# A change to a kernel

A Trainium2 kernel in Tile. Each change is traced through the code before it is run; then its result is given, and at the end why.

## The inputs

From the reference program:

~~~python
D_MODEL = 1024
BATCH = 1
SEQ = 512
DEPTH = 2
N_A = DEPTH // 2
N_B = DEPTH - N_A
CONV_W = 3
HEAD_DIM = 64
N_HEADS = D_MODEL // HEAD_DIM
N_KV_HEADS = 4
GROUP = N_HEADS // N_KV_HEADS
WINDOW = 128
BLOCK = 128
ROT_DIM = HEAD_DIM // 4
ROPE_THETA = 500000.0
D_FF = ((8 * D_MODEL // 3 + 255) // 256) * 256
EPS = 1e-6
NEG = -1e30
kernel_name = "yoco_shortconv_swa_sink_hybrid"
_drawn_inputs = setup_inputs
def setup_inputs(seed: int = 0) -> dict:
    key = jax.random.key(seed)
    ks = jax.random.split(key, 24)
    f32 = jnp.float32
    D, F = D_MODEL, D_FF
    QD = N_HEADS * HEAD_DIM
    KVD = N_KV_HEADS * HEAD_DIM
    def nrm(k, shape, fan_in):
        return jax.random.normal(k, shape, f32) * (fan_in ** -0.5)
    def gain(k, shape):
        return 1.0 + 0.05 * jax.random.normal(k, shape, f32)
    return {
        "x": jax.random.normal(ks[0], (BATCH, SEQ, D), f32),
        "a_pre_norm": gain(ks[1], (N_A, D)),
        "a_w_in": nrm(ks[2], (N_A, D, 3 * D), D),
        "a_conv_w": nrm(ks[3], (N_A, CONV_W, D), CONV_W),
        "a_w_out": nrm(ks[4], (N_A, D, D), D),
        "a_post_norm": gain(ks[5], (N_A, D)),
        "ffn_pre_norm": gain(ks[6], (DEPTH, D)),
        "ffn_w_gate_up": nrm(ks[7], (DEPTH, D, 2 * F), D),
        "ffn_w_down": nrm(ks[8], (DEPTH, F, D), F),
        "ffn_post_norm": gain(ks[9], (DEPTH, D)),
        "kv_norm": gain(ks[10], (D,)),
        "w_kv": nrm(ks[11], (D, 2 * KVD), D),
        "b_pre_norm": gain(ks[12], (N_B, D)),
        "b_w_q": nrm(ks[13], (N_B, D, QD), D),
        "b_sinks": 0.5 * jax.random.normal(ks[14], (N_B, N_HEADS), f32),
        "b_w_o": nrm(ks[15], (N_B, QD, D), QD),
        "b_post_norm": gain(ks[16], (N_B, D)),
    }
def setup_inputs(seed=0):
    import zlib
    import numpy as np
    out = dict(_drawn_inputs(seed))
    spreads = {}
    factors = {'b_sinks': 5.944}
    for name, (base, spread) in spreads.items():
        noise = np.random.default_rng([zlib.crc32(name.encode()), seed]).standard_normal(out[name].shape)
        drawn = base * np.exp(spread * noise) if base else spread * noise
        out[name] = __import__('jax').numpy.asarray(drawn.astype(out[name].dtype))
    for name, factor in factors.items():
        out[name] = (out[name] * factor).astype(out[name].dtype)
    return out
~~~

## The kernel

This version passes the check below. Parts that the changes do not touch are left out, as marked.

~~~python
from contextlib import ExitStack
import numpy as np
import concourse.bass as bass
import concourse.tile as tile
from concourse import mybir
from concourse._compat import with_exitstack
from concourse.masks import make_identity
F32 = mybir.dt.float32
F32R = mybir.dt.float32r
AF = mybir.ActivationFunctionType
ALU = mybir.AluOpType
PSUM = bass.MemoryType.PSUM
P = 128
D = 1024
S = 512
KT = D // P
F = 2816
NF = F // P
ROUNDS = [(0, 6), (6, 10), (10, 14), (14, 18), (18, 22)]
PLAIN = 2
ADDED = (1, 2, 3, 4, 5, 7)
BEGIN = {
# ... lines 23 to 27 left out
CONV = (
    "c2 u2 b2 c3 u3 b3 c4 u4 b4 c5 u5 P1 P5 b5 P6 P3 c6 P7 P2 u6 P4 b6 w0 c7 u7 w1 b7 w2 w3"
)
LAST = (9, 7, 5, 3)
WARM = 9
LEAD = 2
LINE_LEAD = 3
EARLY_IN, REST_IN = 2, 0
ORDER = (
    "R- T0 g0 S0 O- T1 Q0 M0 Q1 Z0 P0 P1 S1 T2 L0 Q2 L1 G M1 E00 E01 T3 H- Q3 P2 P3 E10 E11 Z1 z0 K W0 L2 L3 A A A N0 W1 W2 N1 W3 g1 z1"
)
STEP = {
    "S": "scores", "M": "maxima", "E": "exponents", "N": "normalise", "T": "turn", "P": "high",
    "L": "low", "W": "weigh", "O": "out", "Q": "project", "R": "rotate", "H": "split",
    "G": "weights", "Z": "project", "z": "out",
}
N_SLOT, N_WIDE, N_RAW, N_W = 43, 14, 7, 4
EARLY = 4
HD = 64
NH = 16
NKV = 4
NB = 4
EPS = 1e-6
G_APRE, G_KV, G_BPRE = 0, 8, 16
G_FPRE = (24, 32)
G_CONV = 40
N_GAIN = 64
B_CONV, B_ATT, B_FFN = 0, 1, (2, 3)
@with_exitstack
# ... lines 57 to 76 left out
):
    nc = tc.nc
    E = mybir.EngineType
    ALL = {E.PE, E.DVE, E.Activation, E.Pool}
    const = ctx.enter_context(tc.tile_pool(name="const", bufs=1))
    big = ctx.enter_context(tc.tile_pool(name="big", bufs=N_SLOT))
    wides = ctx.enter_context(tc.tile_pool(name="wides", bufs=N_WIDE))
    wraw = ctx.enter_context(tc.tile_pool(name="wraw", bufs=N_RAW))
    wsp = ctx.enter_context(tc.tile_pool(name="wsp", bufs=N_W))
    small = ctx.enter_context(tc.tile_pool(name="small", bufs=3))
    hbm = ctx.enter_context(tc.tile_pool(name="hbm", bufs=1, space=bass.MemoryType.DRAM))
    ps_mm = ctx.enter_context(tc.tile_pool(name="ps_mm", bufs=4, space=PSUM))
    ps_sc = ctx.enter_context(tc.tile_pool(name="ps_sc", bufs=2, space=PSUM))
    ps_pt = ctx.enter_context(tc.tile_pool(name="ps_pt", bufs=2, space=PSUM))
    uid = [0]
    def name(s):
        uid[0] += 1
        return f"{s}_{uid[0]}"
    def slot(s, dt=F32, w=S):
        return big.tile([P, w], dt, tag="slot", name=name(s), padded_shape=[P, S])
    def wide(s, dt=F32):
        return wides.tile([P, D], dt, tag="wide", name=name(s))
    def halves(s, dt=F32):
        w = wide(s, dt)
        return w[:, :S], w[:, S:]
    turn = [0]
    def bank(s, pool=None):
        if pool is None:
            pool = (ps_mm, ps_sc, ps_mm, ps_pt)[turn[0] % 4]
            turn[0] += 1
        return pool.tile([P, S], F32, tag="bank", name=name(s))
    gt = const.tile([P, N_GAIN], F32, name="gt")
    ident = const.tile([P, P], F32, name="ident")
    make_identity(nc, ident)
    ones = const.tile([P, P], F32, name="ones")
    nc.vector.memset(ones, 1.0)
    ones_r = const.tile([P, P], F32R, name="ones_r")
    nc.vector.memset(ones_r.bitcast(F32), 1.0)
    mhalf = const.tile([P, 4], F32, name="mhalf")
    nc.vector.memset(mhalf, -0.5)
    mask = const.tile([P, 2 * P], F32, name="mask")
    snk = const.tile([P, NH], F32, name="snk")
    nsnk = const.tile([P, NH], F32, name="nsnk")
    hs = [None] * NB
    kept = [hbm.tile([P, D], F32, name=f"kept{t}") for t in range(NB)]
    def g(col, k):
        return gt[:, col + k : col + k + 1]
    def fetch(src, n=D):
        raw = wraw.tile([P, D], F32, tag="raw", name=name("raw"))
        dst = raw[:, :n]
        if len(src.shape) == 3:
            src, dst = src.rearrange("k p c -> p k c"), dst.rearrange("p (k c) -> p k c", c=S)
        nc.sync.dma_start(dst, src)
        return raw
    class Two:
        def __init__(self, s, dt):
            self.of = [slot(s, dt) for _ in range(2)]
        def __getitem__(self, at):
            h = at[1].start // S
            return self.of[h][:, at[1].start - h * S : at[1].stop - h * S]
    def split_weights(src, raw=None, slots=False):
# ... lines 138 to 147 left out
        hi = wsp.tile([P, D], F32R, tag="whi", name=name("whi"))
        lo = wsp.tile([P, D], F32R, tag="wlo", name=name("wlo"))
        nc.scalar.activation(hi, raw, AF.Copy)
        nc.vector.tensor_tensor(out=lo, in0=raw, in1=hi.bitcast(F32), op=ALU.subtract)
        return hi, lo
    def mm3(out, whi, wlo, xhi, xlo, start, stop, **kw):
        nc.tensor.matmul(out, whi, xlo, start=start, stop=False, **kw)
        nc.tensor.matmul(out, whi, xhi, start=False, stop=False, **kw)
        nc.tensor.matmul(out, wlo, xhi, start=False, stop=stop, **kw)
    def project(ps, w, x, c0=0, c1=S):
        whi, wlo = w
        for k in range(KT):
            kk = slice(k * P, (k + 1) * P)
            mm3(ps[:, c0:c1], whi[:, kk], wlo[:, kk], x[k][0][:, c0:c1], x[k][1][:, c0:c1],
                k == 0, k == KT - 1)
    def unit(ps, t, ws, x, ks, n, k0=0, c0=0, c1=S):
        tk = slice(t * P, (t + 1) * P)
        for k in ks:
            w = ws[k // 2]
            kk = slice((k % 2) * S + c0, (k % 2) * S + c1)
            mm3(ps, x[k0 + k][0][:, tk], x[k0 + k][1][:, tk], w[0][:, kk], w[1][:, kk],
                k == 0, k == n - 1)
    xt = [halves("xt") for _ in range(KT // 2)]
    xt = [xt[k // 2][k % 2] for k in range(KT)]
    first = [wraw.tile([P, D], F32, tag="raw", name=name("raw")) for _ in range(3)]
    def piece(queue, i, c0, c1):
        queue.dma_start(first[i][:, c0:c1], w_in[0, i, :, c0:c1])
# ... lines 175 to 188 left out
    nc.sync.dma_start(xt[6], xT[6])
    nc.sync.dma_start(xt[7], xT[7])
    later = [fetch(w_in[1, t]) for t in range(min(3, N_RAW - 3))]
    class Update:
        def __init__(self, mix, gain, gpres):
            self.mix, self.gpres, self.gain = mix, gpres, gain
            self.s, self.v, self.r = (
                small.tile([P, n], F32, tag=tag, name=name(tag))
                for tag, n in (("us", 12), ("uv", 8), ("ur", 8))
            )
            self.x = [[None] * KT for _ in gpres]
            self.xn, self.banks, self.parts = {}, {}, {}
            self.leaves = False
        def load(self, queue=nc.sync):
            self.G, self.junk = wide("G"), wide("junk")
            queue.dma_start(self.G, behind[self.gain].partition_broadcast(P))
        def take(self, t, half, ps):
            m = self.mix[t][:, half * S : (half + 1) * S]
            nc.vector.tensor_tensor(out=m, in0=ps, in1=m, op=ALU.add)
        def square_mix(self, t, half):
            m = self.mix[t][:, half * S : (half + 1) * S]
            i = 2 * t + half
            nc.scalar.activation(self.junk[:, :S], m, AF.Square, scale=1 / 32,
                                 accum_out=self.s[:, i : i + 1])
        def take_quarter(self, t, c, ps):
            m = self.mix[t][:, S + c : S + c + 256]
            i = 2 * t
            if c:
                nc.vector.tensor_scalar(out=self.s[:, i : i + 1], in0=self.s[:, i : i + 1],
                                        scalar1=self.s[:, 8:9], scalar2=EPS, op0=ALU.add,
                                        op1=ALU.add)
            nc.vector.tensor_tensor(out=m, in0=ps[:, :256], in1=m, op=ALU.add)
            if not c:
                nc.scalar.activation(self.junk[:, S : S + 256], m, AF.Square, scale=1 / 32,
                                     accum_out=self.s[:, 8:9])
                return
            nc.vector.tensor_tensor_reduce(out=self.junk[:, S : S + 256], in0=m, in1=m,
                                           scale=1 / D, scalar=self.s[:, i : i + 1],
                                           op0=ALU.mult, op1=ALU.add,
                                           accum_out=self.v[:, t : t + 1])
            nc.gpsimd.tensor_tensor(out=self.r[:, t : t + 1], in0=self.v[:, t : t + 1],
                                    in1=mhalf[:, :1], op=ALU.pow)
        def scale(self, t, half):
            c = slice(half * S, (half + 1) * S)
            m = self.mix[t][:, c]
            nc.vector.tensor_tensor(out=m, in0=m, in1=self.G[:, c], op=ALU.mult)
        def mean(self, t):
            nc.vector.tensor_scalar(
                out=self.v[:, t : t + 1], in0=self.s[:, 2 * t : 2 * t + 1],
                scalar1=self.s[:, 2 * t + 1 : 2 * t + 2], scalar2=EPS, op0=ALU.add, op1=ALU.add,
            )
            nc.gpsimd.tensor_tensor(out=self.r[:, t : t + 1], in0=self.v[:, t : t + 1],
                                    in1=mhalf[:, :1], op=ALU.pow)
        def update(self, t, c0=0, c1=D):
            c = slice(c0, c1)
            nc.vector.scalar_tensor_tensor(
                out=hs[t][:, c], in0=self.mix[t][:, c], scalar=self.r[:, t : t + 1],
                in1=hs[t][:, c], op0=ALU.mult, op1=ALU.add,
            )
            if self.leaves:
                nc.sync.dma_start(kept[t], hs[t])
        def square(self, t):
            nc.scalar.activation(self.junk, hs[t], AF.Square, scale=1 / 32,
                                 accum_out=self.s[:, 8 + t : 9 + t])
        def mean2(self, t):
            i = 4 + t
            nc.vector.tensor_scalar(
                out=self.v[:, i : i + 1], in0=self.s[:, 8 + t : 9 + t], scalar1=EPS,
                scalar2=None, op0=ALU.add,
            )
            nc.gpsimd.tensor_tensor(out=self.r[:, i : i + 1], in0=self.v[:, i : i + 1],
                                    in1=mhalf[:, :1], op=ALU.pow)
        def norm(self, t):
            self.xn[t] = wide("xn")
            nc.scalar.activation(self.xn[t], hs[t], AF.Copy, scale=self.r[:, 4 + t : 5 + t])
        def turn(self, b, ts):
            hf = ts[0] // 2
            if (b, hf) not in self.banks:
                self.banks[b, hf] = bank("xt", (ps_pt, ps_sc)[b % 2])
            ps = self.banks[b, hf]
            for f in (b, b + 4):
                for t in ts:
                    c = (f // 4) * 256 + (t % 2) * P
                    nc.tensor.transpose(ps[:, c : c + P], self.xn[t][:, f * P : (f + 1) * P],
                                        ident)
        def split(self, n, f, hf):
            if self.x[n][f] is None:
                self.x[n][f] = (slot("xhi", F32R), slot("xlo", F32R))
            hi, lo = self.x[n][f]
            c = slice(hf * 256, (hf + 1) * 256)
            src = self.banks[f % 4, hf][:, (f // 4) * 256 : (f // 4 + 1) * 256]
            nc.scalar.activation(hi[:, c], src, AF.Copy, scale=g(self.gpres[n], f))
            nc.vector.scalar_tensor_tensor(
                out=lo[:, c], in0=src, scalar=g(self.gpres[n], f), in1=hi[:, c].bitcast(F32),
                op0=ALU.mult, op1=ALU.subtract,
            )
        def keep(self, b, hf, vector=False):
            for i in range(2):
                if (i, hf, b // 2) not in self.parts:
                    self.parts[i, hf, b // 2] = slot("part")
                out = self.parts[i, hf, b // 2][:, (b % 2) * 256 : (b % 2 + 1) * 256]
                src = self.banks[b, hf][:, i * 256 : (i + 1) * 256]
                gain = g(self.gpres[0], b + 4 * i)
                if vector:
                    nc.vector.tensor_scalar(out=out, in0=src, scalar1=gain, scalar2=None,
                                            op0=ALU.mult)
                else:
                    nc.scalar.activation(out, src, AF.Copy, scale=gain)
        def factors(self):
            x = self.x[0]
            made = {p: [] for p in range(1, 8)}
            for p, k0, c in ((1, 0, 0), (2, 4, 0), (3, 4, 256)):
                made[p] = [[a[:, c : c + 256] for a in x[k0 + k]] for k in range(4)]
            for j in range(2):
                q11, q21, q12, q22 = (self.parts[i, hf, j] for hf in range(2) for i in range(2))
                nc.vector.tensor_tensor(out=q11, in0=q11, in1=q12, op=ALU.subtract)
                nc.vector.tensor_tensor(out=q12, in0=q22, in1=q12, op=ALU.subtract)
                nc.vector.scalar_tensor_tensor(out=q22, in0=q22, scalar=-1.0, in1=q11,
                                               op0=ALU.mult, op1=ALU.subtract)
                nc.vector.scalar_tensor_tensor(out=q21, in0=q22, scalar=-1.0, in1=q21,
                                               op0=ALU.mult, op1=ALU.subtract)
                for p, q in ((6, q22), (5, q11), (7, q12), (4, q21)):
                    two = wide("xt", F32R)
                    hi, lo = two[:, :S], two[:, S:]
                    two = two.rearrange("p (i c) -> p i c", i=2)
                    nc.scalar.activation(hi, q, AF.Copy)
                    nc.vector.tensor_tensor(out=lo, in0=q, in1=hi.bitcast(F32),
                                            op=ALU.subtract)
                    made[p] += [[hi[:, c : c + 256], lo[:, c : c + 256], two[:, :, c : c + 256]]
                                for c in (0, 256)]
            return made
    class Ahead:
        def __init__(self, srcs):
            self.srcs, self.raws, self.ready = list(srcs), [], []
            self.fetch(2)
        def fetch(self, n):
            for _ in range(n):
                if self.srcs:
                    self.raws.append(fetch(self.srcs.pop(0)))
        def slots(self):
            self.ready.append(split_weights(None, self.raws.pop(0), True))
            self.fetch(1)
        def hi(self):
            raw = self.raws.pop(0)
            hi = wsp.tile([P, D], F32R, tag="whi", name=name("whi"))
            lo = wsp.tile([P, D], F32R, tag="wlo", name=name("wlo"))
            nc.scalar.activation(hi, raw, AF.Copy)
            self.begun = raw, hi, lo
        def lo(self):
            raw, hi, lo = self.begun
            nc.vector.tensor_tensor(out=lo, in0=raw, in1=hi.bitcast(F32), op=ALU.subtract)
            self.ready.append((hi, lo))
            self.fetch(1)
        def one(self):
            self.hi()
            self.lo()
    class Raw:
        def __init__(self, *srcs):
            self.srcs = srcs
            self.widths = [s.shape[0] * S if len(s.shape) == 3 else D for s in srcs]
            self.n = sum(self.widths)
        def fetch(self):
            self.tile, c = wraw.tile([P, D], F32, tag="raw", name=name("raw")), 0
            for src, n in zip(self.srcs, self.widths):
                dst = self.tile[:, c : c + n]
                if len(src.shape) == 3:
                    src, dst = (src.rearrange("k p c -> p k c"),
                                dst.rearrange("p (k c) -> p k c", c=S))
                nc.sync.dma_start(dst, src)
                c += n
    class Job:
        alone = slots = False
        begun = None
        def __init__(self, raws, run, then=None, make=None):
            self.raws, self.run, self.then, self.make = raws, run, then, make
        def add(self):
            if self.make:
                raw = self.raws[0].tile
                nc.vector.tensor_tensor(out=raw, in0=raw, in1=self.raws[1].tile, op=ALU.add)
        def prepare(self):
# ... lines 369 to 375 left out
            hi = wsp.tile([P, D], F32R, tag="whi", name=name("whi"))
            lo = wsp.tile([P, D], F32R, tag="wlo", name=name("wlo"))
# ... lines 378 to 389 left out
        def prepare(j):
            if 0 <= j < len(jobs):
                jobs[j].prepare()
            while n[0] < len(raws) and (n[0] < N_RAW or raws[n[0] - N_RAW].last <= j):
                raws[n[0]].fetch()
                n[0] += 1
            if j + 1 < len(jobs):
                jobs[j + 1].add()
# ... lines 398 to 410 left out
    class Sums:
        def __init__(self, blocks, shape, every=True):
            self.blocks = blocks
            n = 4 if every else 2
            self.sums = [hbm.tile(shape, F32, name=name("hsum")) for _ in range(n)]
            a, b, c, d = blocks
            ab, ac, *rest = self.sums
            self.steps = [[(ab, a, None), (ac, a, None)], [(ab, b, ALU.add), (ac, c, ALU.add)]]
            if every:
                abc, abcd = rest
                self.steps[0] += [(abc, c, None), (abcd, d, None)]
                self.steps += [[(abc, ab, ALU.add)], [(abcd, abc, ALU.add)]]
        def step(self):
            issues.extend(self.steps.pop(0))
    issues = []
    def issue(n, behind=None):
        for dst, src, op in issues[:n]:
# ... lines 428 to 434 left out
            if behind is not None:
                tc.add_manual_dep(
# ... lines 437 to 450 left out
    def sum_on(at):
        issue(len(issues))
        if at in BEGIN:
            summing.append(sums_of[BEGIN[at]])
        for x in summing:
            x.step()
        summing[:] = [x for x in summing if x.steps]
    def pair_sums(gr, to):
# ... lines 459 to 461 left out
        s1, s2, s3, s4 = (p[:, c : c + 256].rearrange("p (r c) -> p r c", r=2)
                          for p in sums for c in (0, 256))
        e = slot("a11", F32R)
        h, lo = (e[:, c : c + 256].rearrange("p (r c) -> p r c", r=2) for c in (0, 256))
        t = [(e[:, :256], e[:, 256:])]
        to.append(t)
        def first():
            nc.scalar.activation(h, a11, AF.Copy)
            nc.vector.tensor_tensor(out=lo, in0=a11, in1=h.bitcast(F32), op=ALU.subtract)
        def add(p, q, u, v, w):
            nc.vector.tensor_tensor(out=p, in0=u, in1=v, op=ALU.subtract)
            nc.vector.scalar_tensor_tensor(out=q, in0=p if w is a11 else s2, scalar=-1.0,
                                           in1=w, op0=ALU.mult, op1=ALU.subtract)
        def split(src):
            hi, lo = slot("ahi", F32R), slot("alo", F32R)
            nc.scalar.activation(hi, src, AF.Copy)
            nc.vector.tensor_tensor(out=lo, in0=src, in1=hi.bitcast(F32), op=ALU.subtract)
            t.append((hi, lo))
        parts = [first, lambda: add(s1, s2, a22, a21, a11), lambda: add(s3, s4, a11, a21, a12)]
        return parts + [lambda src=src: split(src) for src in (*sums, gr[:, S:])]
    def left(t, p, r):
        n, c, step = {1: (0, 0, 1), 5: (1, 0, 1), 6: (1, 2, 1), 7: (2, 0, 1), 3: (2, 2, 1),
                      2: (3, 0, 2), 4: (3, 1, 2)}[p]
        c += step * r
        return [x[:, c * P : (c + 1) * P] for x in t[n]]
    def seven(acts, n, mix, first):
        banks, left_of = {}, {p: n for p in range(1, 8)}
        chain = {1: "X", 6: "X", 7: "X", 4: "X", 5: "Z", 3: "Z", 2: "Y"}
        pools = {"X": ps_mm, "Y": ps_pt, "Z": ps_sc}
        into = {1: (0, 0), 2: (0, 0), 6: (0, 1), 3: (0, 1), 5: (1, 1), 7: (1, 1), 4: (1, 0)}
        begun = set()
        def product(p, ks, hi, lo):
            bs = chain[p]
            opened = bs not in banks
            if opened:
                banks[bs] = [bank("p" + bs.lower(), pools[bs]) for _ in range(2)]
            for n, k in enumerate(ks):
                kk = slice(n * S, (n + 1) * S)
                left_of[p] -= 1
                for r in range(2):
                    ah, al = left(acts[k], p, r)
                    mm3(banks[bs][r], ah, al, hi[:, kk], lo[:, kk], opened and n == 0,
                        left_of[p] == 0 and p in (4, 3, 2), skip_group_check=True)
            if left_of[p]:
                return
            i, half = into[p]
            for r in range(2):
                t = 2 * r + i
                if mix[t] is None:
                    mix[t] = wide("mix")
                m = mix[t][:, half * S : (half + 1) * S]
                if first and (t, half) not in begun:
                    begun.add((t, half))
                    nc.scalar.activation(m, banks[bs][r], AF.Copy, scale=1.0 - 2 * half)
                else:
                    nc.vector.tensor_tensor(out=m, in0=m, in1=banks[bs][r],
                                            op=ALU.subtract if half else ALU.add)
        return product
    xs = [(slot("xhi", F32R), slot("xlo", F32R)) for _ in range(KT)]
    rows = slot("rrow")
    cols = small.tile([P, 4], F32, tag="cols", name=name("cols"))
    ws = [[wsp.tile([P, D], F32R, tag=tag, name=name(tag)) for tag in ("whi", "wlo")]
          for _ in range(3)]
    begun = [[bank("pcub", ps_mm if 3 * f + i < 4 else ps_sc) for i in range(3)]
             for f in range(2)]
    sums = small.tile([P, 4], F32, tag="sums", name=name("sums"))
    squares = wide("squares")
    def square(b):
        nc.scalar.activation(squares, hs[b], AF.Square, scale=1 / 32,
                             accum_out=sums[:, b : b + 1])
    with tc.manual_schedule(engines=ALL):
        warm = small.tile([P, 1], F32, tag="warm", name=name("warm"))
        nc.scalar.activation(warm, ones[:, 0:1], AF.Copy)
        idle = bank("idle", ps_pt)
        for _ in range(WARM):
            nc.tensor.matmul(idle[:, :P], ones, ones, start=True, stop=True)
        def first_hi(i, c0, c1):
            nc.scalar.activation(ws[i][0][:, c0:c1], first[i][:, c0:c1], AF.Copy)
        def first_lo(i, c0, c1):
            nc.vector.tensor_tensor(out=ws[i][1][:, c0:c1], in0=first[i][:, c0:c1],
                                    in1=ws[i][0][:, c0:c1].bitcast(F32), op=ALU.subtract)
        def token_hi(k):
            nc.scalar.activation(xs[k][0], xt[k], AF.Copy, scale=g(G_APRE, k))
        def token_lo(k):
            nc.vector.scalar_tensor_tensor(
                out=xs[k][1], in0=xt[k], scalar=g(G_APRE, k), in1=xs[k][0].bitcast(F32),
                op0=ALU.mult, op1=ALU.subtract,
            )
        FIRST = {0: [(0, 0, P), (0, P, 384)], 1: [(0, 384, 768)], 2: [(0, 768, D), (1, 0, S)],
                 4: [(1, S, D)], 5: [(2, 0, S)], 6: [(2, S, D)]}
        for k in range(KT):
# ... lines 553 to 559 left out
            for i in range(3):
                for t in range(3):
                    n = 3 * k + t
                    whi, wlo = (w[:, n % KT * P : (n % KT + 1) * P] for w in ws[n // KT])
                    nc.tensor.matmul(begun[0][t], (whi, wlo, whi)[i], xs[k][i == 2],
                                     start=k == i == 0, stop=k == KT - 1 and i == 2)
        later += [fetch(w_in[1, t]) for t in range(len(later), 3)]
        for b in range(NB):
            hs[b] = wide("h")
            nc.sync.dma_start(hs[b], x[b])
        nc.sync.dma_start(mask, tables[:, 2 * S :])
# ... lines 571 to 576 left out
        square(3)
        project(begun[1][0], ws[0], xs)
        v = small.tile([P, 4], F32, tag="v", name=name("v"))
        nc.vector.tensor_scalar(out=v, in0=sums, scalar1=EPS, scalar2=None, op0=ALU.add)
# ... lines 581 to 594 left out
    both = []
# ... lines 596 to 606 left out
        def first(pc):
            nc.vector.tensor_tensor(out=cr, in0=pc, in1=rows, op=ALU.mult)
        def second(pu):
            nc.vector.tensor_tensor(out=ur, in0=pu, in1=rows, op=ALU.mult)
            eng.tensor_tensor(out=cu, in0=cr, in1=ur, op=ALU.mult)
        def taps():
            nc.vector.tensor_scalar(out=t, in0=cu, scalar1=g(G_CONV, 16 + f), scalar2=None,
                                    op0=ALU.mult)
            for lag, tap in ((1, 1), (2, 0)):
                nc.vector.scalar_tensor_tensor(
                    out=t[:, lag:], in0=cu[:, : S - lag], scalar=g(G_CONV, 8 * tap + f),
                    in1=t[:, lag:], op0=ALU.mult, op1=ALU.add,
                )
        def third(pb):
            nc.vector.tensor_tensor(out=br, in0=pb, in1=rows, op=ALU.mult)
            eng.tensor_tensor(out=y, in0=t, in1=br, op=ALU.mult)
        def split():
            hi, lo = slot("yhi", F32R), slot("ylo", F32R)
            nc.scalar.activation(hi, y, AF.Copy)
            nc.vector.tensor_tensor(out=lo, in0=y, in1=hi.bitcast(F32), op=ALU.subtract)
            ys.append((hi, lo))
        def end():
            if f >= KT // 2:
                return [split, lambda: res.load(nc.scalar)] if f == KT - 2 else [split]
            if f % 2 == 0:
                return []
            p = pair_sums(both[-1], acts)
            return [lambda i=i: (p[i](), p[i + 1]()) for i in (0, 2, 4)]
# ... lines 635 to 637 left out
        def run(i):
            def products(job):
                if i == 0:
                    steps_of.extend(conv(f))
                pss.append(bank("pcub", pools[i]))
                project(pss[i], job.w, xs)
            return products
# ... lines 645 to 667 left out
        def late():
            parts = []
            for f in range(2):
                first, second, taps, third, end = conv(f)
                first(begun[f][0])
                second(begun[f][1])
                parts += [taps, lambda third=third, f=f: third(begun[f][2])]
                sum_on(f"c{f}")
                issue(len(issues))
            return parts + end()
        product = seven(acts, 2, mix_c, True)
        b11, b12, b22, b21 = (Raw(w_ob[b]) for b in range(4))
        line = {
            f"P{p}": Job(raws, lambda job, p=p: product(p, range(2), *job.w), None, len(raws) > 1)
            for p, *raws in ((1, b11), (5, b11, b12), (6, b11, b22), (3, b22), (7, b12, b22),
                             (2, b21), (4, b11, b21))
        }
        pools = {"p": ps_pt, "m": ps_mm, "s": ps_sc}
        for f, of in zip(range(2, KT), ("ppm", "mmm", "ssp", "mmp", "mms", "spm")):
# ... lines 687 to 693 left out
    def tile_done(res, t, square=True):
        if t > 0:
            res.mean2(t - 1)
        res.scale(t, 0)
        res.mean(t)
        if t > 0:
            res.norm(t - 1)
        res.scale(t, 1)
        res.update(t)
        if square:
            res.square(t)
    def close(ws, x, k0, res, ahead, then=None, each=2):
        n = len(x) - k0
        def part(ps, t, half, ks):
            unit(ps, t, ws[len(ws) // 2 * half :], x, ks, n, k0)
# ... lines 709 to 740 left out
        def some(i):
            for n, *f in pieces[i]:
                if n == "keep":
                    res.keep(f[0], 0, f[1])
                elif n == "weights":
                    ahead.slots()
                else:
                    res.split(n, f[0], 0)
# ... lines 749 to 761 left out
    def project_first(pss, ws, x, then):
        for hf in range(2):
            c = slice(hf * 256, (hf + 1) * 256)
            for ks in ((0, 1), *((k,) for k in range(2, KT))):
                for ps, (whi, wlo) in zip(pss, ws):
                    for k in ks:
                        kk = slice(k * P, (k + 1) * P)
                        mm3(ps[:, c], whi[:, kk], wlo[:, kk],
                            x[k][0][:, c], x[k][1][:, c], k == 0, k == KT - 1)
                for k in ks:
                    then(hf, k)
    def first_weights(l):
        return ([w_gu[l, f, j] for f in range(2) for j in range(2)]
                + [w_gb[l, 0, b] for b in range(2)])
# ... lines 776 to 779 left out
        def sums_on():
            sum_on("o1")
            issue(len(issues))
        close(ws, ys, 0, res, ahead, sums_on)
    def ffn(l, before, ahead, gain, gpres, following):
        xs = before.x[0]
        pair = []
        def gate_pair(pg, pu):
            if not pair:
                pair.append(wide("gr"))
            j = len(pair) - 1
            pair.append(None)
# ... lines 792 to 799 left out
        def gate_jobs(q, factors, out, to, then):
# ... lines 801 to 811 left out
            if q == 0:
                pools = {"X": ps_sc, "Y": ps_pt, "Z": ps_mm}
                raws[1], raws[2] = [], []
                split = {1: ahead.ready[4], 2: ahead.ready[5]}
            banks, kept = {}, []
            def tiles(a):
                return a.rearrange("p (e c) -> p e c", e=2)
            def take(p):
                x, y, z = (banks.get(c) for c in "XYZ")
                st, u, gr = kept
                g0, g1 = (gr.rearrange("p (e h c) -> p e h c", e=2, h=2)[:, :, h]
                          for h in range(2))
                def add(out, a, b):
                    nc.vector.tensor_tensor(out=out, in0=a, in1=b, op=ALU.add)
                if p == 2:
                    add(g0, tiles(y), tiles(st))
                elif p == 5:
                    nc.scalar.activation(u, z, AF.Copy)
                elif p == 3:
                    add(g1, tiles(z), tiles(st))
                else:
                    for e in range(2):
                        a, b = x[e][:, :256], x[e][:, 256:]
                        ste, ue = (v[:, e * 256 : (e + 1) * 256] for v in (st, u))
                        if p == 7:
                            add(ue, a, ue)
                            add(ue, b, ue)
                            continue
                        nc.scalar.activation(ste, a, AF.Copy)
                        if p != 1:
                            add(ste, b, ste)
                if p == 4:
                    for g, m in ((g0, st), (g1, u)):
                        nc.vector.scalar_tensor_tensor(out=g, in0=tiles(m), scalar=-1.0, in1=g,
                                                       op0=ALU.mult, op1=ALU.mult)
            def run(p):
                def products(job):
                    if not kept:
                        kept.extend([slot("st"), slot("st"), wide("gr")])
                    whi, wlo = split[p] if p in split else job.w
                    c = chain[p]
                    opened = c not in banks
                    if opened:
                        banks[c] = ([bank("gx", pools[c]) for _ in range(2)] if c == "X"
                                    else bank("g" + c.lower(), pools[c]))
                    steps = [(e, k, slice(e * S + k * P, e * S + (k + 1) * P))
                             for e in range(2) for k in range(4)]
                    kw = {"skip_group_check": True}
                    if c == "X" and len(factors[p][0]) == 3:
                        for e, k, kk in steps:
                            nc.tensor.matmul(banks[c][e], whi[:, kk], factors[p][k][2],
                                             start=opened and k == 0, stop=False, **kw)
                        for e, k, kk in steps:
                            nc.tensor.matmul(banks[c][e][:, :256], wlo[:, kk], factors[p][k][0],
                                             start=False, stop=k == 3 and p == 4, **kw)
                    else:
                        for e, k, kk in steps:
                            out = (banks[c][e][:, :256] if c == "X"
                                   else banks[c][:, e * 256 : (e + 1) * 256])
                            mm3(out, whi[:, kk], wlo[:, kk], *factors[p][k][:2],
                                opened and k == 0 and (c == "X" or e == 0),
                                e == 1 and k == 3 and p in (2, 3), **kw)
                    take(p)
                return products
            def gate():
                nc.scalar.activation(kept[2], kept[2], AF.Silu)
            def end():
                late = out(kept[2], to)
                then()
                return late
            return [Job(raws[p], run(p), {3: gate, 4: end}.get(p), len(raws[p]) > 1)
                    for p in (1, 2, 6, 5, 7, 3, 4)]
        def pair_acts(gr, to):
            for c in (0, S):
                hi, lo = slot("ahi", F32R), slot("alo", F32R)
                nc.scalar.activation(hi, gr[:, c : c + S], AF.Copy)
                nc.vector.tensor_tensor(out=lo, in0=gr[:, c : c + S], in1=hi.bitcast(F32),
                                        op=ALU.subtract)
                to.append((hi, lo))
# ... lines 891 to 902 left out
            def run(parts):
                def products(job):
                    at = 0
                    for p, c in parts:
                        product(p, cs[c], *(w[:, at : at + S * len(cs[c])] for w in job.w))
                        at += S * len(cs[c])
                return products
# ... lines 910 to 918 left out
        with tc.manual_schedule(engines=ALL):
# ... lines 920 to 923 left out
            def then(hf, k):
                if hf == 0 and k in (5, 6):
                    for b in ((0, 1), (2, 3))[k - 5]:
                        before.turn(b, (2,))
                if hf == 0 and k == 6:
                    for b in range(4):
                        before.turn(b, (3,))
# ... lines 931 to 940 left out
            def late():
                parts = [gate_pair(*pss[i : i + 2]) for i in (0, 2)][1]
                sum_on(f"{l}f1")
                return parts
# ... lines 945 to 960 left out
            def weights(half, j):
                return w_dn[l, half : 4 - half : 3 - 2 * half, f0 // 2 + j]
# ... lines 963 to 1015 left out
    def values(j, k):
        w = wv[k // 4]
        kk = slice((k % 4) * 256, (k % 4 + 1) * 256)
        tk = slice(j * P, (j + 1) * P)
        mm3(pv[j], xkv[k][0][:, tk], xkv[k][1][:, tk], w[0][:, kk], w[1][:, kk],
            k == 0 and j % 2 == 0, k == KT - 1 and j % 2 == 1, skip_group_check=True)
# ... lines 1022 to 1025 left out
    def rope(ps, eng):
        sh = slot("sh")
        nc.vector.stream_shuffle(sh, ps, swap)
        a = slot("ra")
        nc.vector.tensor_tensor(out=a, in0=ps, in1=ctab, op=ALU.mult)
        eng.tensor_tensor(out=sh, in0=sh, in1=stab, op=ALU.mult)
        eng.tensor_tensor(out=a, in0=a, in1=sh, op=ALU.add)
        return a
    def rope_split(a, eng):
        hi, lo = slot("rhi", F32R), slot("rlo", F32R)
        nc.scalar.activation(hi, a, AF.Copy)
        eng.tensor_tensor(out=lo, in0=a, in1=hi.bitcast(F32), op=ALU.subtract)
        return hi, lo
    class Queries:
        def __init__(self, t):
            self.t = t
            self.ps = None
        def weights(self):
            self.w = split_weights(w_q[self.t])
        def project(self, part):
            if part == 0:
                self.ps = bank("pq", ps_pt if self.t < 2 else ps_mm)
            whi, wlo = self.w
            for k in (2 * part, 2 * part + 1):
                kk = slice(k * P, (k + 1) * P)
                mm3(self.ps, whi[:, kk], wlo[:, kk], *xq[k], k == 0, k == KT - 1)
        def rotate(self, eng=nc.gpsimd):
            self.rot = rope(self.ps, eng)
        def split(self, eng=nc.gpsimd):
            self.hi, self.lo = rope_split(self.rot, eng)
    class Heads:
        def __init__(self, t):
            self.t = t
            self.pss, self.pe, self.nm, self.sums, self.turned = {}, {}, {}, {}, {}
        def spans(self, half):
            return [(i, slice(i * 256, i * 256 + (P if half == i == 0 else 256)))
                    for i in range(2)]
# ... lines 1063 to 1076 left out
        def maxima(self, half):
            pss = self.pss[half]
            nm = small.tile([P, 2, 2], F32, tag="nm", name=name("nm"))
# ... lines 1080 to 1090 left out
        def exponents(self, half, i):
            pe, nm = self.pe[half], self.nm[half]
            if i == 0:
                se = small.tile([P, 2, 2], F32, tag="se", name=name("se"))
                rs = small.tile([P, 2, 2], F32, tag="rs", name=name("rs"))
# ... lines 1096 to 1107 left out
        def normalise(self, half):
            se, rs = self.sums[half]
            pe = self.pe[half]
            nc.vector.tensor_tensor(out=se, in0=se, in1=rs, op=ALU.add)
            rd = small.tile([P, 2, 2], F32, tag="rd", name=name("rd"))
            nc.vector.reciprocal(out=rd, in_=se)
            for i, cc in self.spans(half):
                for e in range(2):
                    nc.vector.tensor_scalar(
                        out=pe[e][:, cc], in0=pe[e][:, cc], scalar1=rd[:, e, i : i + 1],
                        scalar2=None, op0=ALU.mult,
                    )
        def turn(self, j):
            pt = bank("pt", ps_pt)
            nq = 2 if j < NB - 1 else 1
            for e in range(2):
                for typ in range(nq):
                    n = j + typ
                    c = (n % 2) * 256 + (P if typ == 0 and n > 0 else 0)
                    nc.tensor.transpose(
                        pt[:, (e * nq + typ) * P : (e * nq + typ + 1) * P],
                        self.pe[n // 2][e][:, c : c + P], ident,
                    )
            if nq == 2:
                phi, plo = slot("phi", F32R), slot("plo", F32R)
                self.turned[j] = phi, plo, pt, phi, plo
            else:
                view = [p.rearrange("p (e c) -> p e c", e=2)[:, :, P:] for p in last_p]
                self.turned[j] = *last_p, pt[:, :256].rearrange("p (e c) -> p e c", e=2), *view
        def high(self, j):
            _, _, pt, phi, plo = self.turned[j]
            nc.scalar.activation(phi, pt, AF.Copy)
        def low(self, j):
            _, _, pt, phi, plo = self.turned[j]
            nc.vector.tensor_tensor(out=plo, in0=pt, in1=phi.bitcast(F32), op=ALU.subtract)
        def weigh(self, j):
            if j == 0:
                self.po = bank("po", ps_mm)
            hk = 2 * (self.t // 4)
            phi, plo = self.turned[j][:2]
            q = min(j, NB - 2) * P
            for e in range(2):
                vc = slice((2 * hk + e) * HD, (2 * hk + 2 + e) * HD)
                pc = slice(e * 256, (e + 1) * 256)
                mm3(self.po[:, q : q + 256], vt[j][0][:, vc], vt[j][1][:, vc],
                    phi[:, pc], plo[:, pc], j == 0 and e == 0, j == NB - 1 and e == 1,
                    skip_group_check=True)
        def out(self):
            hi, lo = slot("ohi", F32R), slot("olo", F32R)
            nc.scalar.activation(hi, self.po, AF.Copy)
            nc.vector.tensor_tensor(out=lo, in0=self.po, in1=hi.bitcast(F32), op=ALU.subtract)
            at.append((hi, lo))
    class Early:
        def __init__(self, u):
            self.half, self.t = u // NB, u % NB
        def project(self):
            self.ps = bank("pe", ps_mm)
            unit(self.ps, self.t, early_w[2 * self.half :], at, range(EARLY), EARLY)
        def out(self):
            if self.half == 0:
                mix_o[self.t] = wide("mixo")
            nc.scalar.activation(mix_o[self.t][:, self.half * S : (self.half + 1) * S], self.ps,
                                 AF.Copy)
# ... lines 1171 to 1175 left out
    at = []
    with tc.manual_schedule(engines=ALL):
        last_tile(res, [[(0, 4)], [(0, 5)], [], [(0, 6), (0, 7), (1, 0), (1, 1)],
                        [(1, f) for f in (4, 5, 2, 3, 6, 7)]])
        for hf in range(2):
            c = slice(hf * 256, (hf + 1) * 256)
            for k in range(KT):
                kk = slice(k * P, (k + 1) * P)
                for ps, (whi, wlo) in zip(pk, wk):
                    mm3(ps[:, c], whi[:, kk], wlo[:, kk], xkv[k][0][:, c], xkv[k][1][:, c],
                        k == 0, k == KT - 1)
                values(2 * hf, k)
                values(2 * hf + 1, k)
                if hf == 0 and k >= 6:
                    for b in (2 * k - 12, 2 * k - 11):
                        res.turn(b, (2, 3))
# ... lines 1192 to 1195 left out
            if hf == 0:
# ... lines 1197 to 1200 left out
                qs[0].w, qs[1].w = ahead.ready[4:]
        vt = [halves("vt", F32R) for _ in range(NB)]
        for pair in vt:
            for v in pair:
                nc.gpsimd.memset(v.bitcast(F32), 0.0)
        last_p = [slot("lp", F32R) for i in range(2)]
        for p in last_p:
            nc.gpsimd.memset(p.bitcast(F32), 0.0)
# ... lines 1209 to 1279 left out
    def cols(v):
        return np.asarray(v).reshape(KT, P).T
    def stationary(w, n):
        w = np.asarray(w)
        k = w.shape[0] // P
        return w.reshape(k, P, n, P).transpose(2, 1, 0, 3).reshape(n, P, k * P)
# ... lines 1286 to 1288 left out
    def moving(w):
        w = np.asarray(w)
        return w.reshape(-1, 2, P, 2, S).transpose(3, 0, 2, 1, 4).reshape(2, -1, P, 2 * S)
    def blocks(w):
        w = np.asarray(w).reshape(-1, 2, P, 2, S).transpose(1, 3, 0, 2, 4)
        return np.stack([w[0, 0], w[0, 1], w[1, 1], w[1, 0]])
# ... lines 1295 to 1339 left out
def kernel(**inputs):
# ... lines 1341 to 1344 left out
    for n, a in _lay_out(**inputs).items():
        arrays[f"in_{n}_dram"] = a
        args.append(nc.dram_tensor(f"in_{n}_dram", a.shape, mybir.dt.from_np(a.dtype),
                                   kind="ExternalInput").ap())
    args.append(nc.dram_tensor("out_0_dram", (NB, P, D), F32, kind="ExternalOutput").ap())
# ... lines 1350 to 1354 left out
~~~

## The check

Each version is built for the chip and then run in the instruction-level simulator with its race detector on. The run must end, and the outputs must be finite and agree with the reference within bounds. A version can fail by a data race, a semaphore race, a deadlock, NaN or inf, wrong values, a read of memory that it has not written, or a refusal by the build. The simulator fills memory that was never written with NaN and refuses most reads of bytes that still belong to an earlier tile. Tile gives a tile its slot at its first write; tiles of one tag take their slots in the order in which the code first writes them, while other ready work may be reordered; a deadlock over slots is found when the kernel is built. The race detector takes semaphore waits and drains, with what follows from them, as order. Queue order serves between TensorE's matmuls and transposes, except in the row-tile case below; on another engine it does not order a compute instruction's write after an earlier compute instruction's read, whatever the distance. It also counts as data races, when nothing orders them, two engines on one PSUM bank and 32-partition quadrant, reads included; two matmuls from different row tiles of one tiling mode into one bank and quadrant; and two Pool instructions in which different Q7 cores both read or both write the same 16 partitions, the cores being counted from each operand's start partition. A wait on an engine's compute instruction covers its earlier compute instructions. Most reads of SBUF or PSUM bytes last written under another tensor's name are refused, padding included.

## Change 1, to the kernel above

~~~diff
--- before.py
+++ after.py
@@ -41,7 +41,8 @@
     "L": "low", "W": "weigh", "O": "out", "Q": "project", "R": "rotate", "H": "split",
     "G": "weights", "Z": "project", "z": "out",
 }
-N_SLOT, N_WIDE, N_RAW, N_W = 43, 14, 7, 4
+N_SLOT, N_WIDE, N_RAW, N_W = 35, 18, 7, 4
+BOTH = 4
 EARLY = 4
 HD = 64
 NH = 16
@@ -198,6 +199,7 @@
             )
             self.x = [[None] * KT for _ in gpres]
             self.xn, self.banks, self.parts = {}, {}, {}
+            self.both = [None] * KT
             self.leaves = False
         def load(self, queue=nc.sync):
             self.G, self.junk = wide("G"), wide("junk")
@@ -272,6 +274,10 @@
                     nc.tensor.transpose(ps[:, c : c + P], self.xn[t][:, f * P : (f + 1) * P],
                                         ident)
         def split(self, n, f, hf):
+            if self.x[n][f] is None and n == 0 and f < BOTH:
+                two = wide("xhl", F32R)
+                self.x[n][f] = two[:, :S], two[:, S:]
+                self.both[f] = two.rearrange("p (i c) -> p i c", i=2)
             if self.x[n][f] is None:
                 self.x[n][f] = (slot("xhi", F32R), slot("xlo", F32R))
             hi, lo = self.x[n][f]
@@ -298,7 +304,9 @@
             x = self.x[0]
             made = {p: [] for p in range(1, 8)}
             for p, k0, c in ((1, 0, 0), (2, 4, 0), (3, 4, 256)):
-                made[p] = [[a[:, c : c + 256] for a in x[k0 + k]] for k in range(4)]
+                made[p] = [[a[:, c : c + 256] for a in x[k0 + k]]
+                           + [two[:, :, c : c + 256] for two in self.both[k0 + k :][:1] if two]
+                           for k in range(4)]
             for j in range(2):
                 q11, q21, q12, q22 = (self.parts[i, hf, j] for hf in range(2) for i in range(2))
                 nc.vector.tensor_tensor(out=q11, in0=q11, in1=q12, op=ALU.subtract)
@@ -517,7 +525,8 @@
                     nc.vector.tensor_tensor(out=m, in0=m, in1=banks[bs][r],
                                             op=ALU.subtract if half else ALU.add)
         return product
-    xs = [(slot("xhi", F32R), slot("xlo", F32R)) for _ in range(KT)]
+    xs = [halves("xhl", F32R) if k < BOTH else (slot("xhi", F32R), slot("xlo", F32R))
+          for k in range(KT)]
     rows = slot("rrow")
     cols = small.tile([P, 4], F32, tag="cols", name=name("cols"))
     ws = [[wsp.tile([P, D], F32R, tag=tag, name=name(tag)) for tag in ("whi", "wlo")]
@@ -838,8 +847,7 @@
                             add(ue, b, ue)
                             continue
                         nc.scalar.activation(ste, a, AF.Copy)
-                        if p != 1:
-                            add(ste, b, ste)
+                        add(ste, b, ste)
                 if p == 4:
                     for g, m in ((g0, st), (g1, u)):
                         nc.vector.scalar_tensor_tensor(out=g, in0=tiles(m), scalar=-1.0, in1=g,
@@ -857,7 +865,7 @@
                     steps = [(e, k, slice(e * S + k * P, e * S + (k + 1) * P))
                              for e in range(2) for k in range(4)]
                     kw = {"skip_group_check": True}
-                    if c == "X" and len(factors[p][0]) == 3:
+                    if c == "X":
                         for e, k, kk in steps:
                             nc.tensor.matmul(banks[c][e], whi[:, kk], factors[p][k][2],
                                              start=opened and k == 0, stop=False, **kw)
@@ -866,10 +874,8 @@
                                              start=False, stop=k == 3 and p == 4, **kw)
                     else:
                         for e, k, kk in steps:
-                            out = (banks[c][e][:, :256] if c == "X"
-                                   else banks[c][:, e * 256 : (e + 1) * 256])
-                            mm3(out, whi[:, kk], wlo[:, kk], *factors[p][k][:2],
-                                opened and k == 0 and (c == "X" or e == 0),
+                            mm3(banks[c][:, e * 256 : (e + 1) * 256], whi[:, kk], wlo[:, kk],
+                                *factors[p][k][:2], opened and e == k == 0,
                                 e == 1 and k == 3 and p in (2, 3), **kw)
                     take(p)
                 return products
~~~

### Trace

1. Hunks in order.
   - Pools: `N_SLOT` 43→35 (tag `slot`, 2 KiB each), `N_WIDE` 14→18 (tag `wide`, 4 KiB each), new `BOTH = 4`.
   - `Update.__init__`: new list `self.both`.
   - `Update.split`: for n == 0 and f < 4, hi and lo become halves of one `wide("xhl")`.
   - `factors`: product 1 gains a third operand, a [P, 2, 256] view.
   - Conv inputs `xs`: k < 4 come from `halves`.
   - `take`: p == 1 now also adds columns 256: of the X bank.
   - `run`: every X product takes the double-width matmul. The `else` branch serves only Y and Z.

2. Space. Before, 43·2 + 14·4 = 142 KiB. After, 35·2 + 18·4 = 142 KiB. The other pools are unchanged, so the byte total is the same. Capacity in bytes is settled, but not how many tiles of each tag can be live together.

3. Third operand, product 1. For k = 0, `self.both[0:][:1]` is `[view 0]`; for k = 3 it is `[view 3]`. Products 2 and 3 have k0 = 4, and `both[4..7]` stay None, so their entries have length 2 and they take the `else` branch with `[:2]`. Is index [2] present for all of 1, 6, 7 and 4? The factor loop gives three entries to 6, 5, 7 and 4, and the new code gives them to 1. The assignment of chain letters in `gate_jobs` is left out, but the names in `take` (2: y, 5 and 3: z, the rest: x) agree with this.

4. Arithmetic of product 1. `two[:, :, 0:256]` is hi columns 0..255 followed by lo columns 0..255. The first matmul puts whi·hi in bank columns 0..255 and whi·lo in 256..511, 512 fp32 in all, which is one bank. The second adds wlo·hi into `[:256]`. `take` copies a, then adds b. That is the same three terms as `mm3`.
   Does the start flag spoil anything? e = 0, k = 0 clears bank X[0] and e = 1, k = 0 clears X[1]. The wlo loop runs afterwards with start=False, so those bits are already set. The Trainium skill's PSUM page says a write without the first flag adds where the bit is set, which is what is needed here. Columns 256.. are written before `take` reads b. Values hold.

5. Later X products. In the old code product 1 wrote only columns 0..255, and product 6 then overwrote cleared bits in columns 256..511. Now product 6 accumulates onto product 1's lo part. Is that consistent with `take`? For products 6 and 4, `take` copies a, which holds the running sum, and adds b, which now holds the running lo sum. So st is the cumulative X, as before. For 7, `ue` gains a and b, again the full running X. The total U1 = P1 + P6 always needed P1's lo term; it used to sit in a and now sits in b, and every reader adds both. No value is lost.

6. Y and Z start flag: `opened and e == k == 0` parses as e == k and k == 0. The old condition, for c not X, was `opened and k == 0 and e == 0`. These are identical.

7. New tiles: who writes them before a read? `split` writes hi[:, c] and lo[:, c] for hf 0 and hf 1. The view for c = 0 needs only hf = 0, and both halves lie in the same tile name. In the conv part, `token_hi` and `token_lo` write `xs[k][0]` and `xs[k][1]` whole, and project reads slices of them. `halves` returns two 2-D slices, and `.bitcast(F32)` on slices of this sort was already used on `hi` in `factors`. These close.

8. Wide demand. At the start: xt 4, xhl 4, hs 4, squares 1, which is 13 of 18. In the feed-forward part: factors make 2·4 = 8, plus mix 4, plus gr, plus xhl 4. The xhl addition matches the +4.

9. Slot demand. The feed-forward part and the conv part each hold one n == 0 set of inputs, so they lose 8 slots and need 8 fewer. Does the attention part also need 8 fewer? Its queries read `*xq[k]`, the second normalised set (`gpres` index 1). The condition `n == 0 and f < BOTH` leaves that set at 8 pairs, 16 slots. The set that moved to wides, xkv, is read by the K and V projections and is dead afterwards. So here the pool shrinks by 8 while the live slot set does not.

10. Count by hand in the heads loop. `ORDER` has `R- T0 g0 S0 O- T1 Q0 ... P0 P1 S1 T2 L0 Q2 ... H- Q3`. Rotation of the next tile comes before the projection steps, so the projected tile appears to be t+2 at step t; the driver of this order is left out.
    - First trip, t = 0: xq 16, rotated K (two 128-row tiles, hi and lo, by `rope_split`) 4, `last_p` 2, current query hi/lo 2, next query's `sh`/`ra` 2, one phi/plo 2. That is 28 and fits.
    - Middle, t = 4: `at` holds heads 0..2 after `O-`, 6 more. That is 34, one below the limit, before a second phi/plo pair.
    - t = 5, the last trip that projects a query (tile 7): `at` holds 0..3, 8 slots. 28 + 8 = 36, above 35 and below the old 43.
    If the lead were one tile, the last projection would meet even more `at` pairs.

11. Can something be freed to break this? xq tiles are released only after the last query projection. `at` pairs are read by `Early` and the output projection, after the heads that produced them. `last_p` is needed to the end of the heads. The rotation or phi/plo writes then wait for a slot. On TensorE, `T2` comes before `Q2` and `Q3`, and `turn` takes a `ps_pt` bank, of which there are two. `T0` and `T1` hold them until `high` and `low` have read them, and those need phi and plo slots. So Q2 and Q3 sit behind T2, T2 behind a bank, the bank behind phi/plo, and these behind a slot that xq would free after Q3. That is a cycle, and `tc.manual_schedule` appears to fix the engine orders.

12. Later in the same part, `Early` reads `early_w[2 * self.half :]` with `EARLY` = 4, so each half uses two weights, four in all. Their preparation is left out. If they use the `Two` form (4 slots per weight), they take 16 slots beside `at` at 14, K 4 and `last_p` 2. That is 36, again over 35. This part is likely but unseen.

13. Correction to step 10: the tables `ctab` and `stab` and the pe tiles are allocated in lines left out and were not counted, so 36 is a lower figure on that side. The schedule driver is also unseen, so the exact trip may differ.

14. Weighing. The matmul, PSUM and view changes hold. The rebalance is sound only where the moved inputs are alive. In the attention part the slot pool loses 8 with no matching reduction, and the printed lines already demand more than 35. The forecast is a slot cycle in the heads loop, found when the kernel is built. No value fault or race is expected earlier.

Verdict before the run: it deadlocks (chance of passing: 14 in 100).

### Result

The version deadlocked.

~~~text
DeadlockException: Deadlock detected!
Tile raw_1311_7081 (needed by I-7082, InstDMACopy from kernel.py::130) is waiting for a slot of tag 'raw' of pool 'wraw' (bufs=7); all of that tag's slots are held by raw_1158_6392, raw_1174_6480, raw_1199_6589, raw_1225_6710, raw_1246_6790, raw_1266_6890, raw_1291_6981.
Tile pt_1155_6377 (needed by I-6378, InstMatmult from kernel.py::1133) is waiting for a slot of tag 'bank' of pool 'ps_pt' (bufs=2); all of that tag's slots are held by pt_1136_6303, pt_1146_6334.
Tile plo_1138_6309 (needed by I-6384, InstTensorTensor from kernel.py::1148) is waiting for a slot of tag 'slot' of pool 'big' (bufs=35); all of that tag's slots are held by ctab_942_5216, lp_982_5547, lp_983_5548, ohi_1063_5958, ohi_1104_6145, ohi_1144_6330, olo_1064_5959, olo_1105_6146, olo_1145_6331, phi_1137_6308, phi_1147_6339, ra_1135_6296, rhi_1092_6072, rlo_1093_6073, s_1122_6214, s_1123_6215, s_1151_6349, s_1152_6350, stab_943_5217, xhi_953_5249, xhi_955_5253, xhi_958_5259, xhi_960_5263, xhi_962_5267, xhi_964_5271, xhi_966_5275, xhi_968_5279, xlo_954_5250, xlo_956_5254, xlo_959_5260,  [cut]
If the tiles on a line above must be live at the same time, raise bufs= for their tag or give some of them another tag.
  line 1356, in kernel: with tile.TileContext(nc) as tc:
~~~

## Trying a fix

Steps 9 to 11 found it: the last message line shows plo_1138 refused by 35 held slots, with xhi and xlo from xq among them before the cut, while pt_1155 waits on bufs=2. The clause n == 0 leaves xq at 16 slots; its first four pairs need wides.

~~~diff
--- before.py
+++ after.py
@@ -275,5 +275,5 @@
                                         ident)
         def split(self, n, f, hf):
-            if self.x[n][f] is None and n == 0 and f < BOTH:
+            if self.x[n][f] is None and f < BOTH:
                 two = wide("xhl", F32R)
                 self.x[n][f] = two[:, :S], two[:, S:]
~~~

Moving four xq pairs returns 8 slots to the heads loop, matching the cut from 43 to 35, and uses the 4 added wides once xkv is dead. The risk is the handover: xkv and xq then hold 8 of 18 wides beside xn, h, mix, G and junk. About 15 seem live there, since earlier mix and h tiles have gone, but left-out lines decide the order. The overwritten both entries should be unread, because factors serves feed-forward inputs. Chance of passing: 74 in 100.

The patched version deadlocked.

~~~text
DeadlockException: Deadlock detected!
Tile olo_1274_6922 (needed by I-6924, InstTensorTensor from kernel.py::1164) is waiting for a slot of tag 'slot' of pool 'big' (bufs=35); all of that tag's slots are held by lp_978_5543, lp_979_5544, ohi_1059_5954, ohi_1100_6141, ohi_1140_6326, ohi_1180_6510, ohi_1228_6730, ohi_1273_6921, olo_1060_5955, olo_1101_6142, olo_1141_6327, olo_1181_6511, olo_1229_6731, rhi_1088_6068, rhi_1253_6814, rlo_1089_6069, rlo_1254_6815, s_1248_6797, s_1249_6798, whi_1196_6587, whi_1197_6588, whi_1222_6708, whi_1223_6709, whi_1243_6788, whi_1244_6789, whi_1263_6888, whi_1264_6889, wlo_1198_6589, wlo_1199_6590, [cut]
Tile psc_1282_6954 (needed by I-6956, InstMatmult from kernel.py::1081) is waiting for a slot of tag 'bank' of pool 'ps_sc' (bufs=2); all of that tag's slots are held by psc_1271_6907, psc_1272_6908.
[cut]
~~~

### A second try, on top of the first

The first cause held, but its patch fell short: xq no longer appears, and a shortage like that of step 12 now shows. olo_1274, written by Heads.out for the sixth head, needs a slot. Of 35 holders, 29 are printed: lp 2, ohi 6, olo 5, rhi and rlo 4, s 2, whi 8, wlo 2. The cut hides 6, likely the other wlo. The whi names show four Two pairs, 16 slots. N_SLOT at 35 has no room for them, while xq's four wides are likely free after the last query projection. A repair can move 8 slots there. By name order the pairs at whi_1243 and whi_1263 follow the fifth ohi, 1228, and precede the sixth, 1273; so Two takes halves of a wide exactly while five outputs exist. Earlier pairs stay, since xq may still live.

~~~diff
--- before.py
+++ after.py
@@ -130,7 +130,11 @@
         nc.sync.dma_start(dst, src)
         return raw
+    finished = []
     class Two:
         def __init__(self, s, dt):
-            self.of = [slot(s, dt) for _ in range(2)]
+            if len(finished) == 5:
+                self.of = list(halves(s, dt))
+            else:
+                self.of = [slot(s, dt) for _ in range(2)]
         def __getitem__(self, at):
             h = at[1].start // S
@@ -1164,4 +1168,5 @@
             nc.vector.tensor_tensor(out=lo, in0=self.po, in1=hi.bitcast(F32), op=ALU.subtract)
             at.append((hi, lo))
+            finished.append(self.t)
     class Early:
         def __init__(self, u):
~~~

Two weights in four wides return 8 slots, so the tail of the heads needs 35 where it had 43, and wides reach at most 14 + 4 = 18. Two keeps its slicing, so values stay. The risk is in left-out lines: split_weights may use Two otherwise, or xhl of the last feed-forward part may meet these wides before the early products end. The second message is also cut after psc_1282, which looks like a consequence of the slot wait. Chance of passing: 77 in 100.

The patched version passed the check.

The run confirms both patches together; it was not run on a chip. The weights patch was not tried alone. Together they cure the slot shortage and give up no printed line's purpose, but `len(finished) == 5` ties storage to name order and guesses at left-out lines. "needs 35 where it had 43" and "at most 14 + 4 = 18" are pool limits, not counted demand.

## Why change 1 failed

Tiles that live together must fit the tag's `bufs`, or be moved to another tag when it is cut; the messages and the pool lines show this. Before the change, 43 slots covered every phase.

The first try's run shows that the rule holds per phase: moving xq helps only while xq lives. Once it is dead, the weights in the `Two` form need the room, and the passing version gives two of them four wides.

On a chip. The build stops while the instructions are being ordered, so no program exists and nothing reaches a chip.

The trace in hindsight. Steps 9 and 11 decided it, and step 12 pointed to the second shortage, which the first try's run showed: four weights in the `Two` form.

Step 10 is false in "rotated K (two 128-row tiles, hi and lo, by `rope_split`) 4": the first message has one rhi and one rlo. The run after it, with names lower by 4, still holds that pair at the sixth head, so it is likely a K pair, and the 4 is at most 2 there. It is false in "34, one below the limit": with three heads' outputs 35 were held and a 36th wanted. With the current query's pair it counted 6 `rope_split` tiles where 2 were held, and it counted `sh`/`ra` as 2 where only one `ra` was held. Step 13 rightly added tables and pe tiles: the message holds 2 tables and 4 tiles named `s`, which are likely the pe tiles.

Step 11 is loose in "xq would free after Q3": the last query's projection frees it, later than this trip.

Step 12 repeats "K 4" and puts `at` at 14. The shortage came earlier, with 11 output slots held and the 12th wanted, because query and `s` tiles count too. The two-tile lead in step 10 was also inferred.

To carry over. When a pool's `bufs` is cut because some tiles moved to another tag, count the live tiles of the old tag in every phase, above all where the moved tiles are already dead and others, such as head outputs and early weights, pile up.
